# A change to a kernel

A Trainium2 kernel in raw Bass. Each change is traced through the code before it is run; then its result is given, and at the end why.

## The inputs

From the reference program:

~~~python
D_MODEL = 1024
BATCH = 1
SEQ = 256
DEPTH = 1
PLE_DIM = 256
D_POOL = 512
POOL_WINDOWS = (2, 4, 8, 16)
N_POOL_GROUPS = len(POOL_WINDOWS)
POOL_GROUP = D_POOL // N_POOL_GROUPS
D_ATTN = D_MODEL - D_POOL
N_HEADS = 8
HEAD_DIM = D_ATTN // N_HEADS
MOBA_BLOCK = 256
MOBA_TOPK = 3
Q_CHUNK = 32
NUM_BUCKETS = 32
MAX_DISTANCE = 128
D_FF = 2816
CONV_WIDTH = 3
EPS = 1e-6
D_IN = D_POOL + 3 * D_ATTN
DEPTH_2 = 2
N_MEM = 256
N_MIXERS = 3
HEAD_DIM_2 = 64
MIX_HEADS = 12
MIX_WIDTH = MIX_HEADS * HEAD_DIM_2
XA_HEADS = 4
XA_WIDTH = XA_HEADS * HEAD_DIM_2
OUT_IN = MIX_WIDTH + XA_WIDTH
ROPE_THETA = 500000.0
ROT_DIM = HEAD_DIM_2 // 4
LN_EPS = 1e-5
RMS_EPS = 1e-6
DEEPNORM_ALPHA = (2.0 * DEPTH_2) ** 0.25
DEEPNORM_BETA = (8.0 * DEPTH_2) ** -0.25
NSA_KV_HEADS = 4
NSA_GROUP = MIX_HEADS // NSA_KV_HEADS
NSA_KV_WIDTH = NSA_KV_HEADS * HEAD_DIM_2
CMP_LEN = 32
CMP_STRIDE = 16
CMP_HIDDEN = 128
SEL_BLOCK = 64
SEL_TOPK = 16
WINDOW = 512
NSA_QBLOCK = 32
MLA_Q_RANK = 256
def setup_inputs(seed=0):
    out = dict(first_inputs(seed))
    for name, value in second_inputs(seed + 1).items():
        if name != "x":
            out[name + "_2"] = value
    return out
def setup_inputs(seed=0):
    import zlib
    import numpy as np
    out = dict(_drawn_inputs(seed))
    spreads = {}
    factors = {'conv_b': 3.584,
     'nsa_cmp_pe_2': 6.227,
     'mla_q_norm_2': 8.0,
     'mla_kv_norm_2': 8.0,
     'moe_b_grp_2': 6.314,
     'moe_b_exp_2': 8.0}
    for name, (base, spread) in spreads.items():
        noise = np.random.default_rng([zlib.crc32(name.encode()), seed]).standard_normal(out[name].shape)
        drawn = base * np.exp(spread * noise) if base else spread * noise
        out[name] = __import__('jax').numpy.asarray(drawn.astype(out[name].dtype))
    for name, factor in factors.items():
        out[name] = (out[name] * factor).astype(out[name].dtype)
    return out
~~~

## The kernel

This version passes the check below. Parts that the changes do not touch are left out, as marked.

~~~python
from contextlib import ExitStack
import numpy as np
import concourse.bass as bass
from concourse import mybir
F32 = mybir.dt.float32
F32R = mybir.dt.float32r
I32 = mybir.dt.int32
ALU = mybir.AluOpType
ACT = mybir.ActivationFunctionType
AX = mybir.AxisListType
T, D = 256, 1024
KC = 8
# ... lines 13 to 17 left out
LOGITS_AT = (0, 108)
# ... lines 19 to 30 left out
def constants():
    ident = np.eye(128, dtype=np.float32)
# ... lines 33 to 62 left out
C_ID, C_MASK, C_COK, C_INV, C_CNT, C_RANK, C_UP, C_ONE, C_IOTA = 0, 128, 384, 414, 438, 502, 506, 634, 762
# ... lines 64 to 68 left out
NEAR = 4
NHALF = 19
class Banks:
    def __init__(self, psum, full, evac):
        self.psum, self.full_sem, self.evac_sem = psum, full, evac
        self.fills, self.drains, self.at, self.turn, self.size = [0] * 8, [0] * 8, {}, 0, {}
        self.turn_side = 0
    def plan(self, stage, n, banks, own=True):
        self.size[stage] = n
        for i in range(n):
            b = banks[i % len(banks)]
            self.at[stage, i] = (b, self.fills[b], self.drains[b])
            self.fills[b] += own
            self.drains[b] += 1
    def work(self, stage, n, own=True):
# ... lines 84 to 88 left out
    def ap(self, stage, i):
        return self.psum[self.at[stage, i][0]]
# ... lines 91 to 93 left out
    def full(self, stage, i):
        b, f, _ = self.at[stage, i]
        return self.full_sem[b], f + 1
    def sem_full(self, stage, i):
        return self.full_sem[self.at[stage, i][0]]
    def sem_empty(self, stage, i):
        return self.evac_sem[self.at[stage, i][0]]
    def empty(self, stage, i):
        b, _, d = self.at[stage, i]
        return self.evac_sem[b], d + 1
# ... lines 104 to 114 left out
class Tally:
    def __init__(self):
        self.n = 0
    def next(self):
        self.n += 1
        return self.n
def build(nc, ins, out, const, onehot, scratch):
    ctx = ExitStack()
    with ctx:
        def sb(name, shape, dt=F32):
            return ctx.enter_context(nc.sbuf_tensor(name, shape, dt))
        def sem(name):
            return ctx.enter_context(nc.semaphore(name))
        s_cst, s_mem, s_early, s_small, s_bias, s_p, s_out = (
            sem(f"s_{n}") for n in ("cst", "mem", "early", "small", "bias", "p", "out"))
        s_xin = [sem(f"s_xin{t}") for t in range(2)]
# ... lines 131 to 134 left out
        s_hi = sem("s_hi")
        s_act, s_dve = sem("s_act"), sem("s_dve")
        s_sq, s_ssq = sem("s_sq"), sem("s_ssq")
        s_var, s_rstd = sem("s_var"), sem("s_rstd")
        s_z = sem("s_z")
        s_x = [sem(f"s_x{t}") for t in range(2)]
        s_id = sem("s_id")
        s_gain = sem("s_gain")
        s_first = sem("s_first")
# ... lines 144 to 160 left out
        psum = [ctx.enter_context(nc.psum_tensor(f"ps{i}", [128, 512], F32)) for i in range(8)]
        B = Banks(psum, [sem(f"s_full{i}") for i in range(8)], [sem(f"s_evac{i}") for i in range(8)])
        slots = []
# ... lines 164 to 171 left out
        with ExitStack() as same:
            hTr, yTr = (same.enter_context(nc.sbuf_tensor(n, [128, KC, T], F32R)) for n in ("hTr", "yTr"))
# ... lines 174 to 183 left out
        gains = [gain_rows[:, i * D:i * D + D] for i in range(2)]
# ... lines 185 to 206 left out
        ident = cst[:, C_ID:C_ID + 128]
# ... lines 208 to 211 left out
        def sm(n):
            a = small[:, sm_at[0]:sm_at[0] + n]
            sm_at[0] += n
            return a
# ... lines 216 to 225 left out
        rows = ar(128)
# ... lines 227 to 270 left out
        turned, middle = ring[:, 0:512], ring[:, 512:1024]
# ... lines 272 to 294 left out
        sq, rstd = sm(8), sm(4)
# ... lines 296 to 307 left out
        gmax = sm(10)
        lncols = sm(32).rearrange("p (i w k) -> p i w k", i=2, w=2)
        wsum = sm(40).rearrange("p (i n) -> p i n", i=2)
        pick = sm(32).rearrange("p (t g j) -> p t g j", t=2, g=4)
        gate = sm(32).rearrange("p (t n) -> p t n", t=2)
        most = sm(1)[0:1, :]
        most_i = sm(1).bitcast(I32)[0:1, :]
        pos = sm(32)
        tmp_all = sm(384)
        tmp4 = [tmp_all[:, a:a + 96] for a in range(0, 384, 96)]
        sgt = ang.rearrange("p k n -> p (k n)").rearrange("p (t n) -> p t n", t=2)
        hs = sm(2)
        hid = sm(120).rearrange("p (k n) -> p k n", k=2)
        kcB_all = sm(180)
        kcB = kcB_all.rearrange("p (a c q n) -> p a c q n", a=2, c=3, q=2)
        cms = sm(48).rearrange("p (q h) -> p q h", q=4)
# ... lines 324 to 329 stand in the diff
        beaten = tmp_all[:, 0:240].rearrange("p (g j d) -> p g j d", g=10, j=4)
        place = tmp_all[:, 240:280].rearrange("p (t g j) -> p t g j", t=2, g=5)
        soft = tmp_all[:, 280:320].rearrange("p (g j) -> p g j", j=4)
        shift = tmp_all[:, 320:360].rearrange("p (t n) -> p t n", t=2)
        shifted = tmp_all[:, 0:160].rearrange("p (k n) -> p k n", k=KC)
# ... lines 335 to 339 left out
        def cols(w, kc, n0, n):
            return (lambda a: a[:, 0:kc * n].rearrange("p (c n) -> p c n", c=kc),
                    w[:, n0:n0 + n].rearrange("(c p) n -> p c n", p=128))
        w_in, w_up, w_down, w_n = ins["w_in"][0], ins["w_up"][0], ins["w_down"][0], ins["nsa_w_in_2"][0]
        w_m, w_kv, w_o2 = ins["mla_w_in_2"][0], ins["mem_w_kv_2"], ins["w_out_2"]
        units, piece, name_of = [], [], {}
        def unit(name, parts, m=0, n=0):
            u = len(units)
            name_of[name] = u
            before = units[u - 3]["parts_so_far"] if u >= 3 else 0
            units.append(dict(parts=parts, parts_so_far=before + len(parts), pieces=(len(piece), len(piece) + n)))
            for j in range(n):
                piece.append((u, j, m))
        def by_cols(name, w, n0, n):
            unit(name, [cols(w, KC, n0, n)], 2 * n, KC // 2)
        def half_k(w, h, n):
            return (lambda a: a[:, h * 4 * n:(h + 1) * 4 * n].rearrange("p (c n) -> p c n", c=4),
                    w[h * 512:h * 512 + 512, 0:n].rearrange("(c p) n -> p c n", p=128))
# ... lines 358 to 364 stand in the diff
        memory_units(0)
        for c in range(2):
            by_cols(f"out{c}", ins["w_out"][0], c * 512, 512)
        memory_units(1)
        for u in range(NJ // 2):
            unit(f"up{u}", [(lambda a, gv=gv: a[:, 0:4096].rearrange("p (c n) -> p c n", c=8)[:, :, gv * 256:gv * 256 + 256],
                             w_up[:, gv * DFF + u * 256:gv * DFF + u * 256 + 256].rearrange("(c p) n -> p c n", p=128))
                            for gv in range(2)], 1024, 4)
        for u in range(6):
            n = min(4, NJ - 4 * u)
            unit(f"dn{u}", [(lambda a, n=n: a[:, 0:n * 1024].rearrange("p (c n) -> p c n", c=n),
                             w_down[u * 512:u * 512 + n * 128, :].rearrange("(c p) n -> p c n", p=128))], 1024, n)
        unit("ple", [(lambda a: a[:, 0:2048].rearrange("p (c n) -> p c n", c=2),
                      ins["w_ple"][0].rearrange("(c p) n -> p c n", p=128))])
        for c in range(2):
            by_cols(f"pg{c}", ins["w_ple_gate"][0], c * 512, 512)
# ... lines 381 to 401 left out
        def first_piece(name):
            return units[name_of[name]]["pieces"][0]
# ... lines 404 to 421 left out
        def x_block(t, k, of):
            at = (k % NEAR * (KC // NEAR) + k // NEAR) * 128
            return of[:, t, at:at + 128]
        def logit_block(i, k):
            at = (i * KC + k) * 20 - LOGITS_AT[i]
            return wge[:, :, :, :].rearrange("p i k n -> p (i k n)")[:, at:at + 128]
        def hidden_rows(p, f):
            if p == 7:
                return slice(f * 128, f * 128 + 128)
            return slice(f // 2 * 256 + f % 2, f // 2 * 256 + 256, 2)
# ... lines 432 to 441 left out
            loads = sum(1 for m in range(96) if m % NHALF == n % NHALF)
            return s_wh[n % NHALF], 16 * (i * loads + n // NHALF + 1)
        def half_done(n):
            return 2 * (n // 4) + n % 4 // 2 + 1
        def last_use(*places):
# ... lines 447 to 452 stand in the diff
            B.side(stage, 1)
        for stage in ("q", "k", "v"):
            B.work(stage, 2, own=False)
        B.side("memT", 4)
        settled = {}
        def attention_tiles(a, jobs, pairs):
            settled[a] = list(B.drains)
            B.plan(f"t{a}", jobs, [4, 5])
            B.plan(f"o{a}", pairs, [6, 7] if a else [6], own=False)
            if a == 0:
                B.plan("kv0", 2, [7])
# ... lines 464 to 466 left out
        for stage, n in (("mk1", 1), ("h2a", 2), ("mv1", 2), ("h2b", 2)):
# ... lines 468 to 479 left out
        for stage, n in (("kc", 6), ("ks", 3), ("ch0", 1), ("ch1", 1), ("qt", 3), ("cc0", 1), ("cc1", 1), ("kt", 1), ("cs", 2),
                         ("kw", 3), ("xq", 1), ("pt", 6)):
# ... lines 482 to 496 left out
        for stage, n in (("cq", 1), ("ck", 1)):
# ... lines 498 to 507 left out
        def pair_jobs(heads, make, p0=0):
# ... lines 509 to 560 left out
        def sync_program(e):
# ... lines 562 to 564 left out
            def consumed(name):
                if name in stage_of:
                    return B.full(*stage_of[name])
                return s_cut, units[name_of[name]]["pieces"][1]
            names = list(name_of)
            def load(name, wait=True):
                u = name_of[name]
                if wait and u >= 3:
                    e.wait_ge(*consumed(names[u - 3]))
                for dst, src in units[u]["parts"]:
                    e.dma_start(dst(slots[u % 3]), src).then_inc(s_w[u % 3], 16)
# ... lines 576 to 587 stand in the diff
                    src = src[0].rearrange("k (j p) -> (k j) p", p=128)
                else:
                    src = src[0].rearrange("(j p) -> j p", p=128)
                e.dma_start(rows[at:at + view, :], src).then_inc(s_early, 16)
                at += view
            e.dma_start(relx[0:32, :], ins["rel_bias"]).then_inc(s_early, 16)
            e.dma_start(oh[0:33, :], onehot).then_inc(s_early, 16)
            for k in range(2):
                e.dma_start(pes[16 * k:16 * k + 16, :],
                            ins["nsa_cmp_pe_2"][0, k].rearrange("(c q) d -> c (q d)", q=2)).then_inc(s_early, 16)
            pcol = ins["positions_2"].rearrange("a t -> t a")
            for t in range(2):
                e.dma_start(posi[:, t:t + 1], pcol[t * 128:t * 128 + 128, :]).then_inc(s_early, 16)
            e.dma_start(posi[0:NCMP, 2:3], pcol[31:256:16, :], allow_slow_non_contiguous=True).then_inc(s_early, 16)
            load("in1")
            e.dma_start(mem, ins["mem_2"][0].rearrange("(t p) d -> p t d", p=128)).then_inc(s_mem, 16)
            for name in ("in2", "in3", "mk0"):
                load(name)
            e.wait_ge(*B.empty("rb", 0))
            e.dma_start(scratch, rb[0:8, :].unsqueeze(1).broadcast_to([8, 16, 384])).then_inc(s_bias, 16)
            for i in range(2):
                for j in range(2):
                    k, half = slice(4 * j, 4 * j + 4), slice(512 * j, 512 * j + 512)
                    e.dma_start(wge[:, i, k, 0:4], ins["moe_w_grp_2"][i, half, :].rearrange("(p c) n -> p c n", c=NEAR)).then_inc(s_ln, 16)
                    e.dma_start(wge[:, i, k, 4:20], ins["moe_w_exp_2"][i, half, :].rearrange("(p c) n -> p c n", c=NEAR)).then_inc(s_ln, 16)
                e.dma_start(bge[:, i, 0:4], ins["moe_b_grp_2"][i].partition_broadcast(128)).then_inc(s_small, 16)
                e.dma_start(bge[:, i, 4:20], ins["moe_b_exp_2"][i].partition_broadcast(128)).then_inc(s_small, 16)
                e.dma_start(w2c[:, i, :], ins["nsa_cmp_w2_2"][0, i]).then_inc(s_small, 16)
            e.dma_start(wpool, ins["w_pool"][0].rearrange("g c d -> c g d")).then_inc(s_small, 16)
# ... lines 617 to 622 left out
            e.wait_ge(*B.full("h2a", 1))
            e.wait_ge(*B.full("h2b", 1))
            e.dma_start(pin, ins["p"][0, 0].rearrange("(t p) d -> p t d", p=128)).then_inc(s_p, 16)
            for i in range(2):
                for w, name in enumerate(("ln_g_2", "ln_b_2")):
                    e.dma_start(lncols[:, i, w, :].rearrange("p (j c) -> p j c", c=NEAR),
                                ins[name][i, 0].rearrange("(j p c) -> p j c", p=128, c=NEAR)).then_inc(s_ln, 16)
# ... lines 630 to 637 left out
            def expert_loads(i, held, after):
                s = s_m[i]
                for n in range(NHALF):
                    if i == 0 and n == 1:
                        e.wait_ge(*B.full("qt", 2))
                    elif i == 0 and n == 2:
                        e.wait_ge(*consumed(held[0]))
                    elif i == 0 and n == 4:
                        e.wait_ge(*B.full("pt", 5))
# ... lines 647 to 650 left out
                    elif i == 1 and n == 5:
                        e.wait_ge(*B.full("mt5", 1))
# ... lines 653 to 660 left out
                    elif n == 18:
                        e.wait_ge(*B.full(f"lg{i}1", 0))
# ... lines 663 to 707 left out
        def tensor_program(e):
            before = {}
            def claim(stage, i):
                sem_, n = B.free(stage, i)
                if n:
                    e.wait_ge(sem_, n)
                return B.ap(stage, i)
            def await_empty(*stages):
                for stage in stages:
                    for sem_, n in B.all_empty(stage):
                        e.wait_ge(sem_, n)
            def keep_on(bank, n, width=256):
                for _ in range(n):
                    e.matmul(bank[:, 0:width], ident, mask if width == 256 else ident, start=True, stop=True)
            def turn_row(stage, i0, t, src):
                for c in range(2):
                    bk = claim(stage, i0 + c)
                    for q in range(4):
                        kc = 4 * c + q
                        ins_ = e.transpose(bk[:, q * 128:q * 128 + 128], src[:, t, kc * 128:kc * 128 + 128], ident)
                    ins_.then_inc(B.sem_full(stage, i0 + c))
            def turn_cols(stage, src, c0, chunks, step=128):
                for c in range(0, chunks, 2):
# ... lines 731 to 735 left out
                    ins_.then_inc(B.sem_full(stage, c // 2))
            def memory_weights(name):
                return slot_of(name)[:, 0:KC * 256].rearrange("p (c n) -> p c n", c=KC)
            def mem_k(i):
# ... lines 740 to 746 left out
                ins_.then_inc(B.sem_full(f"mk{i}", 0))
            def mem_v(i):
                e.wait_ge(*loaded(f"mv{i}"))
                wv = memory_weights(f"mv{i}")
                for t in range(2):
# ... lines 752 to 755 left out
                    ins_.then_inc(B.sem_full(f"mv{i}", t))
            def memory_beside(i, step):
# ... lines 758 to 767 left out
                if step == 3:
                    ins_.then_inc(B.sem_full("kv0", i))
# ... lines 770 to 773 left out
            def cut(p):
                e.wait_ge(s_cut, p + 1)
                return [a[:, 0:piece[p][2]] for a in pieces[p % 4]]
            def tok3_steps(bks, pair, n, p0, steps, each=2, rows=None):
                for j in steps:
                    pc = cut(p0 + j)
                    for t in range(2):
                        if rows and j == 0:
                            for stage, i in rows[t]:
                                e.wait_ge(*B.empty(stage, i))
                        for q in range(each):
                            c = each * j + q
                            ins_ = three(bks[t][:, 0:n], [a[:, c, t * 128:t * 128 + 128] for a in pair],
                                         [a[:, q * n:q * n + n] for a in pc], c == 0, c == KC - 1)
                        ins_.then_inc(s_pc)
            def two_banks(stage, i0):
                return [claim(stage, i0 + t) for t in range(2)]
            def tok3(stage, i0, pair, n, p0, rows=None):
# ... lines 792 to 800 stand in the diff
                            for q in range(2):
                                o = q * n + chunk(c, h)
                                ins_ = three(bks[c][:, h * 256:h * 256 + 256], [a[:, o:o + 128] for a in pc],
                                             [a[:, 2 * j + q, :] for a in pair], j == 0 and q == 0 and h == 0,
                                             j == 3 and q == 1 and h == 1, True)
                        ins_.then_inc(s_pc)
            def pairs(c, h):
                return (2 * c + h) * 128
            def out_proj(stage, pair, p0, rows=None):
                tok3(stage, 0, pair, 512, p0, rows)
                bks = [claim(stage, 2 + t) for t in range(2)]
                for t in range(2):
                    for j in range(4):
                        pc = cut(p0 + 4 + j)
                        for q in range(2):
                            ins_ = three(bks[t][:, :], [a[:, 2 * j + q, t * 128:t * 128 + 128] for a in pair],
# ... lines 817 to 821 left out
            def attention(a):
# ... lines 823 to 826 left out
                for u in range(n + 4):
# ... lines 828 to 841 left out
                    if u == 4:
                        if a == 1:
                            await_empty("pt")
                        keep_on(psum[7], (0, 7, 3)[a])
                    if 3 <= u <= n + 2:
                        for i in (2 * u - 6, 2 * u - 5):
# ... lines 848 to 853 left out
                            ins_.then_inc(B.sem_full(f"t{a}", i))
# ... lines 855 to 858 left out
                    if u >= 4:
                        two = jobs[2 * u - 8:2 * u - 6]
                        t = two[0]["t"]
                        if t == 0:
                            claim(f"o{a}", two[0]["pair"])
                        ob = B.ap(f"o{a}", two[0]["pair"])
                        for i in (2 * u - 8, 2 * u - 7):
                            e.wait_ge(*B.empty(f"t{a}", i))
                        mm = [[(j["v"][q][s], Tr[j["J"] % 4][:, o * 128:o * 128 + 128]) for o, (q, s) in enumerate(j["todo"])]
                              + j.get("extra", []) for j in two]
                        for o in range(len(mm[0])):
                            for j, m in zip(two, mm):
                                hp = j["half"] * 64
                                ins_ = e.matmul(ob[hp:hp + 64, t * 128:t * 128 + 128], *m[o], start=(o == 0),
# ... lines 873 to 887 stand in the diff
            e.wait_ge(s_relx, 1)
            e.matmul(bk[0:8, 0:384], relx[0:33, :], oh[0:33, :], start=True, stop=True).then_inc(B.sem_full("rb", 0))
            bk = claim("pe", 0)
            e.transpose(bk[:, 0:32], pes[0:32, :], ident[0:32, 0:32]).then_inc(B.sem_full("pe", 0))
            feat3("q", 0, h1, 512, pairs, first_piece("in1"))
            e.wait_ge(s_mem, 16)
            for t in range(2):
                turn_row("memT", 2 * t, t, mem)
            feat3("k", 0, h1, 512, pairs, first_piece("in2"))
            tok3("v", 0, h1, 512, first_piece("in3"))
            await_empty("memT")
            attention(0)
            e.wait_ge(s_small, 16 * 7)
            for g in range(4):
                bk = claim("mix", g)
                e.wait_ge(s_mix, g + 1)
                e.matmul(bk[:, 0:256], wpool[:, g, :], uT[:, g, :], start=True, stop=True).then_inc(B.sem_full("mix", g))
            await_empty("o0", "mix")
            out_proj("out", (yTr, hTr), first_piece("out0"))
            mem_k(1)
            e.wait_ge(s_z, 3)
            turn_row("h2a", 0, 0, z)
            mem_v(1)
            e.wait_ge(s_z, 4)
            turn_row("h2b", 0, 1, z)
            keep_on(psum[4], 6)
            await_empty("h2a", "h2b")
# ... lines 915 to 920 left out
            ins_.then_inc(B.sem_full("p", 0))
# ... lines 922 to 943 left out
            await_empty("p")
            wv = slot_of("ple")[:, 0:2048].rearrange("p (c n) -> p c n", c=2)
            for o in range(4):
# ... lines 947 to 954 left out
                ins_.then_inc(B.sem_full("ple", o))
# ... lines 956 to 964 left out
            e.matmul(bk[:, 0:80], cst[:, C_ONE:C_ONE + 128], tmp_all[:, 160:240], start=True, stop=True).then_inc(B.sem_full("gw", 0))
            tok3("n", 2, h1, 512, first_piece("n2"))
            tok3("n", 4, h1, 512, first_piece("n0"))
            for i in range(4):
                e.wait_ge(*B.empty("n", i))
            def turn_compressed(i):
# ... lines 971 to 977 left out
                ins_.then_inc(B.sem_full("kc", i))
            def hidden(kv):
# ... lines 980 to 984 left out
                ins_.then_inc(B.sem_full(f"ch{kv}", 0))
            def compressed(kv):
                e.wait_ge(*B.empty(f"ch{kv}", 0))
# ... lines 988 to 991 left out
                ins_.then_inc(B.sem_full(f"cc{kv}", 0))
# ... lines 993 to 1003 left out
            await_empty("kc")
# ... lines 1005 to 1017 left out
            ins_.then_inc(B.sem_full("kt", 0))
            tok3_steps(bks, h1, 512, p0, range(2, 4))
            await_empty("qt", "kt")
            for t in range(2):
# ... lines 1022 to 1025 left out
                ins_.then_inc(B.sem_full("cs", t))
# ... lines 1027 to 1033 left out
            for i in range(6, 8):
                e.wait_ge(*B.empty("n", i))
            turn_cols("xq", pjB, 2340 - PJ_B, 1)
            e.wait_ge(s_pcn, 2)
            for c in range(6):
# ... lines 1039 to 1042 left out
                ins_.then_inc(B.sem_full("pt", c))
            await_empty("ks", "kw", "xq", "xh", "cc1")
            attention(1)
            await_empty("o1")
# ... lines 1047 to 1281 left out
            def project(n):
                part, kind = n // 2, n % 2
                for t in range(2):
# ... lines 1285 to 1292 left out
                    ins_.then_inc(B.sem_full(f"mp{n}", t))
            def turn_heads(n):
# ... lines 1295 to 1298 left out
                else:
                    await_empty(f"mp{n}")
                    e.wait_ge(s_kp, 2 * part + 2)
                for hh in range(2):
# ... lines 1303 to 1306 left out
                    ins_.then_inc(B.sem_full(f"mt{n}", hh))
# ... lines 1308 to 1310 left out
            await_empty("cq", "ck")
# ... lines 1312 to 1318 left out
            await_empty("o2")
# ... lines 1320 to 1330 left out
        def vector_program(e):
            before = {}
            own, root, hi, at_branch = Own(s_dve), Tally(), Tally(), {}
            def settle():
                e.wait_ge(s_dve, own.n)
            def evac(stage, i, dst, src, scale=None, full=None):
                e.wait_ge(*(full or B.full(stage, i)))
                if scale is None:
                    e.tensor_copy(dst, src).then_inc(B.sem_empty(stage, i))
                else:
                    e.tensor_scalar(dst, src, scale, None, ALU.mult).then_inc(B.sem_empty(stage, i))
            def low(stage, i, dst, src, high, scale=None):
                e.wait_ge(s_hi, hi.next())
                if scale is None:
                    e.tensor_tensor(dst, src, high.bitcast(F32), ALU.subtract).then_inc(B.sem_empty(stage, i))
                else:
                    e.scalar_tensor_tensor(dst, src, scale, high.bitcast(F32), ALU.mult,
                                           ALU.subtract).then_inc(B.sem_empty(stage, i))
            def cut(p0, p1):
                for p in range(p0, p1):
                    u, j, m = piece[p]
                    phi, plo = pieces[p % 4]
                    e.wait_ge(s_cast, p + 1)
                    e.tensor_tensor(plo[:, 0:m], slots[u % 3][:, j * m:j * m + m], phi[:, 0:m].bitcast(F32),
                                    ALU.subtract).then_inc(s_cut)
            def inverse_root(dst, src, eps, scale):
                e.tensor_scalar(dst, src, scale, eps, ALU.mult, ALU.add).then_inc(s_var)
                e.wait_ge(s_rstd, root.next())
            def turned_low(stage, i0, t, dst):
                for c in range(2):
                    at = (slice(None), slice(4 * c, 4 * c + 4), slice(t * 128, t * 128 + 128))
                    low(stage, i0 + c, dst[1][at], B.ap(stage, i0 + c)[:, :].rearrange("p (c t) -> p c t", c=4), dst[0][at])
            def normed(t, gain_loads, squares):
# ... lines 1364 to 1366 left out
                e.scalar_tensor_tensor(z[:, t, :], x[:, t, :], rstd[:, t:t + 1], gains[0][:, :], ALU.mult,
                                       ALU.mult).then_inc(s_z)
            def add_normed(t, gain_loads, squares):
# ... lines 1370 to 1377 left out
                e.tensor_tensor(x[:, t, :], x[:, t, :], z[:, t, :], ALU.add).then_inc(s_x[t])
            def add_stats(stage, i, t, hf, full):
                half = slice(hf * 512, hf * 512 + 512)
                e.wait_ge(*full)
                e.scalar_tensor_tensor(z[:, t, half], x[:, t, half], ALPHA, B.ap(stage, i)[:, :],
                                       ALU.mult, ALU.add).then_inc(B.sem_empty(stage, i))
                e.wait_ge(*B.empty(stage, i))
                own.step(e.bn_stats(st[:, t, hf, :], z[:, t, half]))
            def variance(t):
# ... lines 1387 to 1389 left out
                e.tensor_scalar(rstd[:, t:t + 1], mvv[:, t, 1:2], 1.0, 1e-5, ALU.mult, ALU.add).then_inc(s_var)
# ... lines 1391 to 1396 left out
            def rooted_norm(t, gain_loads, rooted):
                e.wait_ge(s_g[1], 16 * gain_loads)
                e.wait_ge(s_rstd, rooted)
                for part in (slice(0, 512), slice(512, 1024)) if t and gain_loads == 4 else (slice(0, 1024),):
                    e.scalar_tensor_tensor(x[:, t, part], z[:, t, part], rstd[:, t:t + 1], gains[1][:, part], ALU.mult,
                                           ALU.add).then_inc(s_x[t])
# ... lines 1403 to 1416 left out
            def attention(a, out_dst):
                jobs = attn[a]
                n = len(jobs) // 2
                for u in range(n + 5):
                    if u < n:
                        ms = unit_stats(jobs[2 * u]["J"] // 2)
                        for i in (2 * u, 2 * u + 1):
# ... lines 1424 to 1426 left out
                            if u >= 4:
                                e.wait_ge(*B.full(f"t{a}", i - 8))
# ... lines 1429 to 1436 left out
                    if 3 <= u <= n + 2:
                        i = 2 * u - 5
                        J, w = jobs[i]["J"], 128 * len(jobs[i]["todo"])
                        e.wait_ge(*B.full(f"t{a}", i))
                        if J >= 4:
                            e.wait_ge(s_pv, J - 3)
                        e.tensor_copy(Tr[J % 4][:, 0:w], B.ap(f"t{a}", i)[:, 0:w]).then_inc(B.sem_empty(f"t{a}", i))
                    if 5 <= u and jobs[2 * u - 9]["t"]:
                        p = jobs[2 * u - 9]["pair"]
                        low(f"o{a}", p, hTr[:, out_dst + p, :], B.ap(f"o{a}", p)[:, 0:256], yTr[:, out_dst + p, :])
                    if 1 <= u <= n:
# ... lines 1448 to 1453 left out
                            e.reciprocal(ms[:, 2, 0:2 * nq], ms[:, 1, 0:2 * nq]).then_inc(s_rc)
                        else:
                            own.step(e.reciprocal(ms[:, 2, 0:2 * nq], ms[:, 1, 0:2 * nq]))
                            settle()
                            r4 = ms[:, 2, :].rearrange("p (h q) -> p h q", h=2)
# ... lines 1459 to 1481 stand in the diff
                e.wait_ge(s_cst, 16)
                for k in range(3):
                    ins_ = e.tensor_scalar(ang[:, k, :], inv, posf[:, k:k + 1], None, ALU.mult)
                own.step(ins_)
            def reduced(q, shift):
                settle()
                own.step(e.tensor_scalar(kk_, ang, TWO_PI_INV, shift, ALU.mult, ALU.add))
                settle()
                own.step(e.tensor_scalar(kk_, kk_, MAGIC, None, ALU.add))
                settle()
                own.step(e.tensor_scalar(kk_, kk_, MAGIC, None, ALU.subtract))
                cur = ang
                for part in two_pi_parts():
                    settle()
                    own.step(e.scalar_tensor_tensor(trig[:, q, :, :], kk_, -part, cur, ALU.mult, ALU.add))
# ... lines 1497 to 1524 left out
            e.wait_ge(*B.empty("rows", 0))
# ... lines 1526 to 1541 left out
            for u in range(NJ // 2):
# ... lines 1543 to 1557 left out
                for j in (2 * u, 2 * u + 1):
                    e.wait_ge(s_gl, j + 1)
                    g = gbs[j % 3]
                    e.tensor_tensor(g, g, B.ap("up", j)[:, 256:512], ALU.mult).then_inc(B.sem_empty("up", j))
# ... lines 1562 to 1587 left out
            e.wait_ge(*B.empty("ple", 3))
            def gated(t, hf):
                half = slice(hf * 512, hf * 512 + 512)
                e.wait_ge(*B.empty("pg", 2 * hf + t))
# ... lines 1592 to 1615 left out
            e.wait_ge(*B.full("gw", 0))
            sums = B.ap("gw", 0)[:, 0:80].rearrange("p (i w n) -> p i w n", i=2, w=2)
            e.tensor_copy(wsum, sums[:, :, 0, :])
            e.tensor_tensor(bge[:, :, :], sums[:, :, 1, :], bge[:, :, :], ALU.add).then_inc(B.sem_empty("gw", 0))
# ... lines 1620 to 1625 left out
            for t in range(2):
                e.wait_ge(*B.empty("n", 2 + t))
# ... lines 1628 to 1633 left out
            for t in range(2):
                e.wait_ge(*B.empty("n", t))
                e.wait_ge(*B.empty("n", 4 + t))
# ... lines 1637 to 1641 left out
            e.wait_ge(*B.empty("cc0", 0))
# ... lines 1643 to 1841 left out
            def few_tokens(i, s):
# ... lines 1843 to 1860 left out
                def keep_down(p):
                    e.wait_ge(s["gv"], 2 * p + 2)
                    for hf in range(2):
                        part = slice(hf * 512, hf * 512 + 512)
                        e.wait_ge(s["y0"], 2 * p + hf + 1)
                        e.scalar_tensor_tensor(y_parts[1][:, part], psum[2 + hf][:, :], slot_gate[:, p:p + 1],
                                               y_parts[0][:, part].bitcast(F32), ALU.mult,
                                               ALU.subtract).then_inc(s["y1"])
# ... lines 1869 to 1880 left out
                for p in range(8):
# ... lines 1882 to 1887 left out
                    if p == 7:
                        for t in range(2):
                            e.wait_ge(s["rh"], t + 1)
                            e.scalar_tensor_tensor(res_parts[1][:, t, :], x[:, t, :], ALPHA, res_parts[0][:, t, :].bitcast(F32),
                                                   ALU.mult, ALU.subtract).then_inc(s["rl"])
# ... lines 1893 to 1905 left out
            def many_tokens(i, s):
                gates(i)
                for t in range(2):
                    e.tensor_scalar(x[:, t, :], x[:, t, :], rstd[:, t:t + 1], None, ALU.mult).then_inc(s["yx"])
# ... lines 1910 to 1934 left out
            for n, w in enumerate((256, 128)):
                e.tensor_scalar(rsm[:, n, :], sqm[:, n, :], 1.0 / w, 1e-6, ALU.mult, ALU.add).then_inc(s_var)
                root.next()
            e.wait_ge(s_rstd, root.n)
# ... lines 1939 to 1946 left out
            e.wait_ge(*B.full("cq", 0))
# ... lines 1948 to 1950 left out
            ins_.then_inc(B.sem_empty("cq", 0))
# ... lines 1952 to 1954 left out
            def project(n):
# ... lines 1956 to 1959 left out
                if part == 2:
                    e.wait_ge(*B.full("mt0", 1))
                evac(f"mp{n}", 1, qk[:, 1, :, :], B.ap(f"mp{n}", 1)[:, 0:384].rearrange("p (h d) -> p h d", h=4))
                for t in range(2):
                    e.wait_ge(*B.empty(f"mp{n}", t))
# ... lines 1965 to 1997 left out
        def scalar_program(e):
# ... lines 1999 to 2002 left out
            def evac(stage, i, dst, src, scale=None, full=None):
                e.wait_ge(*(full or B.full(stage, i)))
                if scale is None:
                    e.copy(dst, src).then_inc(B.sem_empty(stage, i))
                else:
                    e.mul(dst, src, scale).then_inc(B.sem_empty(stage, i))
            def high(stage, i, dst, src, scale=None, full=None):
                e.wait_ge(*(full or B.full(stage, i)))
                if scale is None:
                    e.copy(dst, src).then_inc(s_hi)
                else:
                    e.mul(dst, src, scale).then_inc(s_hi)
            def turned_high(stage, i0, t, dst):
                for c in range(2):
                    at = (slice(None), slice(4 * c, 4 * c + 4), slice(t * 128, t * 128 + 128))
                    high(stage, i0 + c, dst[at], B.ap(stage, i0 + c)[:, :].rearrange("p (c t) -> p c t", c=4))
# ... lines 2019 to 2026 stand in the diff
                        e.wait_ge(s_pc, 2 * (p - 4) + 2)
                    e.copy(pieces[p % 4][0][:, 0:m], slots[u % 3][:, j * m:j * m + m]).then_inc(s_cast)
            def row_squares(t):
                e.activation(z[:, t, :], x[:, t, :], ACT.Square, accum_out=sq[:, t:t + 1]).then_inc(s_sq)
            def half_squares(stage, i, t, hf):
                n = squares.next()
                e.wait_ge(*B.empty(stage, i))
# ... lines 2034 to 2037 left out
            def attention(a, out_dst):
                jobs = attn[a]
                n = len(jobs) // 2
                for u in range(n + 5):
                    if 3 <= u <= n + 2:
                        i = 2 * u - 6
                        J, w = jobs[i]["J"], 128 * len(jobs[i]["todo"])
                        e.wait_ge(*B.full(f"t{a}", i))
                        if J >= 4:
                            e.wait_ge(s_pv, J - 3)
                        e.copy(Tr[J % 4][:, 0:w], B.ap(f"t{a}", i)[:, 0:w]).then_inc(B.sem_empty(f"t{a}", i))
# ... lines 2049 to 2052 left out
                    if u < n:
                        ms = unit_stats(jobs[2 * u]["J"] // 2)
                        for i in (2 * u, 2 * u + 1):
# ... lines 2056 to 2058 left out
                            if u >= 4:
                                e.wait_ge(*B.full(f"t{a}", i - 8))
                            for q, (lq, kk, w, mk) in enumerate(j["S"]):
                                c, m = slice(q * 256, q * 256 + w), j["half"] * nq + q
# ... lines 2063 to 2066 left out
                    if a == 0 and 3 <= u <= 6:
                        cast(first_piece("out0") + u - 3, first_piece("out0") + u - 2)
                    if a == 0 and u in (4, 9):
                        i = u // 9
                        evac("kv0", i, (mv if i else mkT)[:, 0, :, :], B.ap("kv0", i)[:, :].rearrange("p (c t) -> p c t", c=2))
# ... lines 2072 to 2081 stand in the diff
                evac(stage, 0, dst[:, 0:2, :], B.ap(stage, 0)[:, :].rearrange("p (c t) -> p c t", c=2),
                     -0.125 if stage == "q" else None, used(p0 + 3, 0))
                if stage == "q":
                    for t in range(2):
                        evac("memT", 2 * t, memT[:, 0:4, t * 128:t * 128 + 128],
# ... lines 2087 to 2090 left out
            e.wait_ge(s_id, 16)
            e.activation(table, ident[:, 0:1], ACT.Exp)
            evac("v", 0, vt[:, 0, :], B.ap("v", 0)[:, :], None, used(p0 + 3, 0))
            attention(0, 4)
            e.wait_ge(*B.empty("rows", 0))
# ... lines 2096 to 2112 left out
            for u in range(NJ // 2):
# ... lines 2114 to 2126 left out
                for j in (2 * u, 2 * u + 1):
                    e.wait_ge(*B.empty("up", j))
# ... lines 2129 to 2146 left out
            for i in range(4):
                t, hf = i % 2, i // 2
                e.wait_ge(*(used(p0 + 3, t) if hf == 0 else (s_pc, 2 * p0 + (16 if t else 9))))
                e.activation(sgm[:, t, hf * 512:hf * 512 + 512], B.ap("pg", i)[:, :],
                             ACT.Sigmoid).then_inc(B.sem_empty("pg", i))
# ... lines 2152 to 2162 left out
            def hidden(kv):
                e.wait_ge(*B.full(f"ch{kv}", 0))
# ... lines 2165 to 2167 left out
                e.activation(hid[:, kv, :], b[:, 0:60], ACT.Silu, bias=hs[:, kv:kv + 1]).then_inc(B.sem_empty(f"ch{kv}", 0))
# ... lines 2169 to 2172 left out
            for kv in range(2):
                X = kvX[kv]
                for c in range(0, 5, 2):
                    i = 3 * kv + c // 2
                    m, lo = min(2, 5 - c), 1 if c == 0 else 0
                    e.wait_ge(*B.full("kc", i))
# ... lines 2179 to 2182 left out
                    ins_.then_inc(B.sem_empty("kc", i))
# ... lines 2184 to 2195 left out
            for i in (6, 7):
                e.wait_ge(*B.empty("n", i))
# ... lines 2198 to 2212 left out
            def experts(i):
# ... lines 2214 to 2218 left out
                for j in range(2):
                    for t in range(2):
                        m, half = slice(128 * j, 128 * j + 128), x[:, t, 512 * j:512 * j + 512]
                        if j == 0:
                            e.wait_ge(s_x[t], 4 + 2 * i)
                            e.wait_ge(s_rstd, 9 + 6 * i + t)
                        e.mul(as_rows(x_hi[:, t, :])[:, :, m], by_rows(half), rstd[:, t:t + 1]).then_inc(s_xh)
# ... lines 2226 to 2235 left out
            def few_tokens(i, s):
# ... lines 2237 to 2256 left out
                for p in range(8):
# ... lines 2258 to 2261 left out
                    if p == 7:
                        e.wait_ge(s["rs"], 1)
                        for t in range(2):
                            e.mul(res_parts[0][:, t, :], x[:, t, :], ALPHA).then_inc(s["rh"])
                        e.copy(ident_r, ident).then_inc(s["rh"])
# ... lines 2267 to 2274 left out
                    e.copy(turned, psum[1][:, :]).then_inc(s["ht"])
# ... lines 2276 to 2312 left out
            def project(n):
                part, kind = n // 2, n % 2
                qk = qks[kind][part % 2]
                if part == 2:
                    e.wait_ge(*B.full(f"mt{n - 4}", 1))
# ... lines 2318 to 2320 left out
                for t in range(2):
                    e.wait_ge(*B.full(f"mp{n}", t))
                    b4 = B.ap(f"mp{n}", t)[:, :].rearrange("p (h d) -> p h d", h=4)
                    e.copy(qk[:, t, :, 0:64], b4[:, :, 0:64])
                    e.copy(vm[:, t, 4 * part:4 * part + 4, :], b4[:, :, 64:128]).then_inc(B.sem_empty(f"mp{n}", t))
# ... lines 2326 to 2351 left out
        def pool_program(e):
            before = {}
            root, at_branch = Tally(), {}
            def gain(i, row):
                e.dma_start(gains[i][:, :], row.partition_broadcast(128)).then_inc(s_g[i], 16)
            def inverse_root(dst):
                e.wait_ge(s_var, root.next())
                e.drain()
                e.tensor_tensor(dst, dst, half_pow[:, 0:dst.shape[-1]], ALU.pow).then_inc(s_rstd)
# ... lines 2361 to 2366 left out
                    P = unit_probs(U, nq, w)
                    e.drain()
                    e.tensor_tensor(P, P, unit_stats(U)[:, 2, 0:2 * nq].unsqueeze(2).broadcast_to([128, 2 * nq, w]),
                                    ALU.mult).then_inc(s_nm, 2)
            e.drain()
# ... lines 2372 to 2378 stand in the diff
                e.wait_ge(sem_, n)
            e.wait_ge(s_cst, 16)
            for g in range(4):
                src = uT[:, g, :]
                for k in range(g + 1):
# ... lines 2384 to 2388 left out
                    e.tensor_tensor(dst[:, sh:T], src[:, sh:T], src[:, 0:T - sh], ALU.add)
# ... lines 2390 to 2395 left out
                e.tensor_tensor(uT[:, g, :], src, uT[:, g, :], ALU.subtract).then_inc(s_mix)
# ... lines 2397 to 2404 left out
            e.wait_ge(s_z, 4)
            gain(1, ins["g_ffn_post"][0])
            for j in range(NJ):
                e.wait_ge(s_h2h, j + 1)
                e.drain()
                e.tensor_tensor(h2l[:, j, :], gbs[j % 3], h2h[:, j, :].bitcast(F32), ALU.subtract).then_inc(s_h2)
            for t in range(2):
                inverse_root(rstd[:, 2 + t:3 + t])
            def norm_gains(i):
# ... lines 2414 to 2416 left out
                for w, name in enumerate(("ln_g_2", "ln_b_2")):
                    e.dma_start(z[0:128:32, w, :], ins[name][i, 0].partition_broadcast(4)).then_inc(s_r, 16)
                for w, name in enumerate(("ln_g_2", "ln_b_2")):
                    e.dma_start(gains[w][0:128:32, :], ins[name][i, 1].partition_broadcast(4)).then_inc(s_g[w], 16)
            e.wait_ge(s_x[1], 2)
            e.wait_ge(*B.empty("pe", 0))
# ... lines 2423 to 2463 left out
            for part in range(3):
                for t in range(2):
                    if part == 2:
                        e.wait_ge(*B.full("mt1", 1))
# ... lines 2468 to 2536 left out
~~~

## The check

Each version is built for the chip and then run in the instruction-level simulator with its race detector on. The run must end, and the outputs must be finite and agree with the reference within bounds. A version can fail by a data race, a semaphore race, a deadlock, NaN or inf, wrong values, a read of memory that it has not written, or a refusal by the build. The simulator fills memory that was never written with NaN and refuses most reads of bytes that still belong to an earlier tile. The race detector takes semaphore waits and drains, with what follows from them, as order. Queue order serves between TensorE's matmuls and transposes, except in the row-tile case below; on another engine it does not order a compute instruction's write after an earlier compute instruction's read, whatever the distance. It also counts as data races, when nothing orders them, two engines on one PSUM bank and 32-partition quadrant, reads included; two matmuls from different row tiles of one tiling mode into one bank and quadrant; and two Pool instructions in which different Q7 cores both read or both write the same 16 partitions, the cores being counted from each operand's start partition. A wait on an engine's compute instruction covers its earlier compute instructions. Most reads of SBUF or PSUM bytes last written under another tensor's name are refused, padding included.

## Change 1, to the kernel above

~~~diff
--- before.py
+++ after.py
@@ -324,6 +324,7 @@
         sqm = sm(4).rearrange("p (n t) -> p n t", n=2)
         rsm = sm(4).rearrange("p (n t) -> p n t", n=2)
         slot_gate = sm(8)
+        first_gain = sm(8)
         scores = kcB_all[:, 0:100].rearrange("p (g w) -> p g w", w=10)
         def rivals(o):
             return bass.AP(kcB_all.tensor, kcB_all.offset + o, [list(kcB_all.ap[0]), [10, 10], [1, 4], [1, 3]])
@@ -358,7 +359,8 @@
         def memory_units(i):
             unit(f"mk{i}", [cols(w_kv[i], KC, 0, 256)])
             unit(f"mv{i}", [cols(w_kv[i], KC, 256, 256)])
-        first_half = half_k(w_in, 0, 512)
+        first_quarters = [(lambda a, h=h: a[:, h * 1024:h * 1024 + 1024].rearrange("p (c n) -> p c n", c=2),
+                           w_in[h * 256:h * 256 + 256, 0:512].rearrange("(c p) n -> p c n", p=128)) for h in range(2)]
         unit("in0", [half_k(w_in, 1, 512)], 1024, 4)
         for c in range(1, 4):
             by_cols(f"in{c}", w_in, c * 512, 512)
@@ -447,6 +449,7 @@
             return max(half_done(n) for n in range(96 - NHALF, 96) if n % NHALF in places)
         def block_done(kind, p):
             return 2 * BLOCKS.index((kind, p)) + 2
+        B.plan("g0", 1, [5])
         B.work("h1", 4)
         B.work("u", 2, own=False)
         for stage in ("rows", "rb", "pe"):
@@ -576,12 +579,13 @@
             e.dma_start(x[:, 0, :], ins["x"][0, 0:128, :]).then_inc(s_xin[0], 16)
             e.dma_start(x[:, 1, :], ins["x"][0, 128:256, :]).then_inc(s_xin[1], 16)
             e.dma_start(ident, const[:, 0:128]).then_inc(s_id, 16)
-            e.dma_start(gains[0][:, :], ins["g_mix_pre"][0].partition_broadcast(128)).then_inc(s_gain, 16)
-            e.dma_start(first_half[0](slots[0]), first_half[1]).then_inc(s_first, 16)
+            e.dma_start(rows[0:8, :], ins["g_mix_pre"][0].rearrange("(j p) -> j p", p=128)).then_inc(s_gain, 16)
+            for dst, src in first_quarters:
+                e.dma_start(dst(slots[0]), src).then_inc(s_first, 16)
             load("in0")
             e.dma_start(cst[:, 128:C_ALL], const[:, 128:C_ALL]).then_inc(s_cst, 16)
-            at = 0
-            for name, view in (("g_mix_pre", 8), ("g_ffn_pre", 8), ("pool_scale", 4), ("mla_q_norm_2", 2),
+            at = 8
+            for name, view in (("g_ffn_pre", 8), ("pool_scale", 4), ("mla_q_norm_2", 2),
                                ("mla_kv_norm_2", 1), ("conv_w", 66), ("conv_b", 22)):
                 src = ins[name]
                 if name == "conv_w":
@@ -792,9 +796,12 @@
                 tok3_steps(two_banks(stage, i0), pair, n, p0, range(4), rows=rows)
             def row_tiles(stage):
                 return [[(stage, 2 * t + c) for c in range(2)] for t in range(2)]
-            def feat3(stage, i0, pair, n, chunk, p0):
+            def feat3(stage, i0, pair, n, chunk, p0, turned=None):
                 bks = [claim(stage, i0 + c) for c in range(2)]
                 for j in range(4):
+                    if turned and j % 2 == 0:
+                        for t in range(2):
+                            e.wait_ge(*B.empty(turned, j + t))
                     pc = cut(p0 + j)
                     for c in range(2):
                         for h in range(2):
@@ -873,15 +880,25 @@
                                                 stop=(o == len(m) - 1))
                         ins_.then_inc(s_pv, 2)
             e.wait_ge(s_id, 16)
-            for t in range(2):
-                e.wait_ge(s_z, t + 1)
-                turn_row("h1", 2 * t, t, z)
-            keep_on(psum[7], 11, 128)
-            await_empty("h1")
+            e.wait_ge(s_gain, 16)
+            bk = claim("g0", 0)
+            e.transpose(bk[:, 0:8], rows[0:8, :], ident[0:8, 0:8]).then_inc(B.sem_full("g0", 0))
+            keep_on(psum[6], 5, 128)
+            for c in range(2):
+                for t in range(2):
+                    bk = claim("h1", 2 * c + t)
+                    if c == 0:
+                        e.wait_ge(s_z, t + 1)
+                    for q in range(4):
+                        kc = 4 * c + q
+                        ins_ = e.matmul(bk[:, q * 128:q * 128 + 128], x[:, t, kc * 128:kc * 128 + 128], z[:, t, 0:128],
+                                        start=True, stop=True)
+                    ins_.then_inc(B.sem_full("h1", 2 * c + t))
+            keep_on(psum[7], 8, 128)
             h1 = (hTr, yTr)
-            feat3("u", 0, h1, 512, pairs, first_piece("in0"))
+            feat3("u", 0, h1, 512, pairs, first_piece("in0"), "h1")
             e.wait_ge(s_cst, 16)
-            e.wait_ge(s_early, 16 * 14)
+            e.wait_ge(s_early, 16 * 13)
             bk = claim("rows", 0)
             e.transpose(bk[:, 0:NROWS], rows[0:NROWS, :], ident[0:NROWS, 0:NROWS]).then_inc(B.sem_full("rows", 0))
             bk = claim("rb", 0)
@@ -1459,23 +1476,33 @@
                             e.tensor_tensor(r4, r4, gates, ALU.mult).then_inc(s_rc)
                     if a == 0 and 4 <= u <= 7:
                         cut(first_piece("out0") + u - 4, first_piece("out0") + u - 3)
+            e.wait_ge(s_id, 16)
             for t in range(2):
                 e.wait_ge(s_sq, t + 1)
-                e.tensor_scalar(rstd[:, t:t + 1], sq[:, t:t + 1], 1.0 / D, 1e-6, ALU.mult, ALU.add).then_inc(s_var)
-            e.wait_ge(s_gain, 16)
-            for t in range(2):
-                e.wait_ge(s_xin[t], 16)
-                e.wait_ge(s_rstd, root.next())
-                e.scalar_tensor_tensor(z[:, t, :], x[:, t, :], rstd[:, t:t + 1], gains[0][:, :], ALU.mult,
-                                       ALU.mult).then_inc(s_z)
-            turned_low("h1", 0, 0, (hTr, yTr))
+                inverse_root(rstd[:, t:t + 1], sq[:, t:t + 1], 1e-6, 1.0 / D)
+                e.tensor_scalar(z[:, t, 0:128], ident, rstd[:, t:t + 1], None, ALU.mult).then_inc(s_z)
+                if t == 0:
+                    evac("g0", 0, first_gain, B.ap("g0", 0)[:, 0:8])
+            e.wait_ge(*B.empty("g0", 0))
+            def gained_low(c, t):
+                e.wait_ge(s_hi, hi.next())
+                for q in range(4):
+                    kc, at = 4 * c + q, slice(t * 128, t * 128 + 128)
+                    ins_ = e.scalar_tensor_tensor(yTr[:, kc, at], B.ap("h1", 2 * c + t)[:, q * 128:q * 128 + 128],
+                                                  first_gain[:, kc:kc + 1], hTr[:, kc, at].bitcast(F32), ALU.mult,
+                                                  ALU.subtract)
+                ins_.then_inc(B.sem_empty("h1", 2 * c + t))
+            gained_low(0, 0)
             cut(0, 1)
-            turned_low("h1", 2, 1, (hTr, yTr))
-            cut(1, 4)
+            gained_low(0, 1)
+            gained_low(1, 0)
+            cut(1, 2)
+            gained_low(1, 1)
+            cut(2, 4)
             def angles():
                 own.step(e.memset(posf, 0.0))
                 settle()
-                e.wait_ge(s_early, 16 * 14)
+                e.wait_ge(s_early, 16 * 13)
                 e.tensor_copy(posf[:, 0:2], posi[:, 0:2])
                 own.step(e.tensor_copy(posf[0:NCMP, 2:3], posi[0:NCMP, 2:3]))
                 settle()
@@ -2019,8 +2046,8 @@
             def cast(p0, p1):
                 for p in range(p0, p1):
                     u, j, m = piece[p]
-                    if p == 0:
-                        e.wait_ge(s_first, 16)
+                    if p < 2:
+                        e.wait_ge(s_first, 16 * p + 16)
                     elif j == (0 if u else 2):
                         e.wait_ge(s_w[u % 3], 16 * units[u]["parts_so_far"])
                     if p >= 4:
@@ -2072,10 +2099,21 @@
             for t in range(2):
                 e.wait_ge(s_xin[t], 16)
                 row_squares(t)
-            turned_high("h1", 0, 0, hTr)
+            e.wait_ge(*B.empty("g0", 0))
+            def gained_high(c, t):
+                e.wait_ge(*B.full("h1", 2 * c + t))
+                for q in range(4):
+                    kc = 4 * c + q
+                    ins_ = e.mul(hTr[:, kc, t * 128:t * 128 + 128], B.ap("h1", 2 * c + t)[:, q * 128:q * 128 + 128],
+                                 first_gain[:, kc:kc + 1])
+                ins_.then_inc(s_hi)
+            gained_high(0, 0)
             cast(0, 1)
-            turned_high("h1", 2, 1, hTr)
-            cast(1, 4)
+            gained_high(0, 1)
+            gained_high(1, 0)
+            cast(1, 2)
+            gained_high(1, 1)
+            cast(2, 4)
             for n, (stage, dst) in enumerate((("u", uT), ("q", qT), ("k", kT))):
                 p0 = first_piece(f"in{n}")
                 cast(p0 + 4, p0 + 8)
@@ -2372,7 +2410,7 @@
             e.memset(half_pow, -0.5)
             for t in range(2):
                 inverse_root(rstd[:, t:t + 1])
-            e.wait_ge(s_early, 16 * 14)
+            e.wait_ge(s_early, 16 * 13)
             e.drain()
             e.memset(relx[32:33, :], 1.0).then_inc(s_relx)
             for sem_, n in B.all_empty("u"):
~~~

### Trace

1. The hunks, in order.
- `first_gain = sm(8)`: 8 more fp32 columns of `small`.
- `first_quarters`: chunks 0..3 of slot 0 are now loaded as two DMAs of 2 chunks each.
- `B.plan("g0", 1, [5])`: a fill and a drain on bank 5, before all other stages.
- Sync: the gain goes to `rows[0:8]` on `s_gain`; both quarters increment `s_first`; the early row loads start at row 8.
- `feat3` gains `turned`, with waits at j = 0 and j = 2.
- TensorE: a gain transpose, keep-on matmuls on banks 6 and 7, and `h1` by matmul of `x` with a diagonal in `z[:, t, 0:128]`; early count 13.
- VectorE: diagonal, `g0` evacuation, `gained_low`, cuts 0 / 1 / 2..3; early count 13.
- ScalarE: `cast` waits on `s_first` at 16 and 32; `gained_high`.
- Pool: early count 13.

2. Early count. The list now has `g_ffn_pre`, `pool_scale`, `mla_q_norm_2`, `mla_kv_norm_2`, `conv_w`, `conv_b`: 6 loads. After it come `relx`, `oh`, two `pes`, two `posi` columns and one strided `posi`: 7. The total is 13, as waited in all three places. Rows 0..7 are covered for the later `rows` transpose by TensorE's own `e.wait_ge(s_gain, 16)`. Starting with `at = 8` keeps the old row layout.

3. Gain columns. `rows[0:8]` holds row j = gain[128j..128j+127]. The transpose puts gain[128j+p] at partition p, column j of bank 5, which is what `first_gain[:, kc:kc + 1]` needs. VectorE evacuates after `B.full("g0", 0)`, value 1. ScalarE waits on `B.empty("g0", 0)`, value 1, before `gained_high`, and VectorE waits on it as well. No read of `first_gain` precedes its write. The capacity of `small` is in a left-out line; growth is 32 bytes per partition.

4. Diagonal. `row_squares(t)` writes all of `z[:, t, :]` and increments `s_sq`. VectorE waits for `s_sq` ≥ t+1, so overwriting `z[:, t, 0:128]` is ordered. `inverse_root` increments `s_var` and waits for `s_rstd` at 1, then 2; Pool waits for `s_var` at 1, then 2. Each `s_var` increment follows the preceding `s_rstd` wait, so there is no cycle. `ident` is covered by the added `s_id` wait.

5. Were needed waits lost with the removed VectorE block? It held `s_gain` and `s_xin[t]`. VectorE no longer reads `gains[0]` there. TensorE reads `x[:, t]` after `s_z` ≥ t+1, which follows VectorE's `s_sq` wait, which follows ScalarE's `s_xin[t]` wait and its read of x. That chain carries the arrival of x.

6. Matmul values. `out[m, n] = sum_p x[p, 128kc+m] * diag[p, n]` gives x[n, 128kc+m] * rstd[n], shape [128,128], four per bank in disjoint columns with `start=True` and `stop=True`. Nothing accumulates across them, so clearing written-bits is harmless. Multiplying by gain per partition gives the normed transpose.

7. High and low order. ScalarE issues (c,t) = (0,0), (0,1), (1,0), (1,1); VectorE uses the same order. `s_hi` reaches 1, 2, 3, 4, and `hi.next()` returns 1, 2, 3, 4. VectorE reads an `h1` bank only after ScalarE's four reads of it, since the last `mul` carries the increment and completes after the earlier ones. One PSUM operand per VectorE instruction is legal; `high` is in SBUF.

8. `feat3("u")`. At j = 0 it waits for h1 tiles 0 and 1, chunks 0..3; j = 1 uses chunks 2 and 3, covered. At j = 2 it waits for tiles 2 and 3, chunks 4..7; j = 3 uses chunks 6 and 7. Could the interleaving deadlock? Tiles 2 and 3 are issued by TensorE before `feat3` starts. ScalarE does cast 0, tiles, cast 1, last tile, cast 2..3, and VectorE mirrors that; the pieces use four buffers, so casts 0..3 need no `s_pc`. No wait points backwards. The bank rotation in `work` is left out, but `claim` waits for the previous drain, bank 5's `g0` included. The keep-on outputs on banks 6 and 7 are read by nobody.

9. Weight quarters. Quarter h fills columns h*1024..h*1024+1023 from weight rows h*256 onwards. Unit `in0` has m = 1024, n = 4, so piece 0 reads columns 0..1023 and piece 1 reads 1024..2047. Addresses match; pieces 2 and 3 come from `half_k(w_in, 1, 512)` under `s_w[0]` ≥ 16.

10. Does `s_first` ≥ 16 prove quarter 0 landed? Sync executes, with no wait between trips, `e.dma_start(dst(slots[0]), src).then_inc(s_first, 16)` for h = 0 and h = 1. Both are in flight on one semaphore, final value 32. ScalarE for p = 0 runs `e.wait_ge(s_first, 16 * p + 16)`, which is ≥ 16. The Trainium skill's DMA page ("Why a DMA increments its semaphore by 16 and not by 1") says the up-to-16 engines finish independently, and that two in-flight DMAs sharing a semaphore let a partial count of one be filled by the other. Quarter 0 may have given 12 and quarter 1 given 4, which meets 16 with part of columns 0..1023 missing.

11. Could something order the two? The same issuing queue is no help: the same page states completion is not FIFO per issuing engine. No `wait_ge(s_first, 16)` stands between the issues on sync. ScalarE's earlier `s_xin`, `s_id`-derived and `g0` waits concern other DMAs, and `s_gain` covers only the gain rows. The wait for p = 1 at 32 needs both and is sound; the wait for p = 0 is not. The old code had one DMA and one value, 16. Neighbouring loads either get a semaphore each (`s_xin[t]`) or are waited at their total (`s_early` at 13 loads, `s_small` at 7).

12. Weighing. The arithmetic, the counts, the `h1` pipeline and the gain path all close. The remaining fault is the intermediate wait for 16 on `s_first`, reachable by either of two unordered DMA increments. This is present in the graph on every schedule, independent of timing. The resulting unordered read of slot 0 by `cast(0, 1)` is its data-race side, but the ambiguous wait comes first. The forecast is a semaphore race report at ScalarE's first cast.

Verdict before the run: it fails with a semaphore race (chance of passing: 9 in 100).

### Result

The version failed with a semaphore race.

~~~text
SemaphoreRace: Activation (I-12491) waits for semaphore $148 s_first >= 16, which can be met by SP (I-56) (incremented it to 16) and also by SP (I-57) (incremented it to 32): on hardware the wait may pass after either.
~~~

## Trying a fix

Step 10 found it: SP's I-56 and I-57 are the two quarter loads, taking s_first to 16 and 32, and Activation's I-12491 waits at 16. Quarter 1 needs a separate count; with no free semaphore, s_mem serves, provided sync holds the mem load until quarter 1 lands.

~~~diff
--- before.py
+++ after.py
@@ -581,6 +581,6 @@
             e.dma_start(ident, const[:, 0:128]).then_inc(s_id, 16)
             e.dma_start(rows[0:8, :], ins["g_mix_pre"][0].rearrange("(j p) -> j p", p=128)).then_inc(s_gain, 16)
-            for dst, src in first_quarters:
-                e.dma_start(dst(slots[0]), src).then_inc(s_first, 16)
+            for (dst, src), landed in zip(first_quarters, (s_first, s_mem)):
+                e.dma_start(dst(slots[0]), src).then_inc(landed, 16)
             load("in0")
             e.dma_start(cst[:, 128:C_ALL], const[:, 128:C_ALL]).then_inc(s_cst, 16)
@@ -605,4 +605,5 @@
             e.dma_start(posi[0:NCMP, 2:3], pcol[31:256:16, :], allow_slow_non_contiguous=True).then_inc(s_early, 16)
             load("in1")
+            e.wait_ge(s_mem, 16)
             e.dma_start(mem, ins["mem_2"][0].rearrange("(t p) d -> p t d", p=128)).then_inc(s_mem, 16)
             for name in ("in2", "in3", "mk0"):
@@ -908,5 +909,5 @@
             e.transpose(bk[:, 0:32], pes[0:32, :], ident[0:32, 0:32]).then_inc(B.sem_full("pe", 0))
             feat3("q", 0, h1, 512, pairs, first_piece("in1"))
-            e.wait_ge(s_mem, 16)
+            e.wait_ge(s_mem, 32)
             for t in range(2):
                 turn_row("memT", 2 * t, t, mem)
@@ -2048,5 +2049,5 @@
                     u, j, m = piece[p]
                     if p < 2:
-                        e.wait_ge(s_first, 16 * p + 16)
+                        e.wait_ge(s_mem if p else s_first, 16)
                     elif j == (0 if u else 2):
                         e.wait_ge(s_w[u % 3], 16 * units[u]["parts_so_far"])
~~~

s_first then counts only quarter 0. On s_mem the value 16 can come only from quarter 1, because sync issues the mem load after its own wait for 16, and TensorE waits for both at 32. No semaphore is added, and the new wait depends on a DMA alone, so it closes no cycle. The risks are a use of s_mem in a left-out line and a race that the early stop hid. A pass is likely. Chance of passing: 85 in 100.

The patched version passed the check.

The pass confirms that the two loads sharing `s_first` were the fault; the patched version was not run on a chip. The patch cures it and keeps both quarters. A separate count was not strictly needed: a wait on sync for `s_first` at 16 between the two issues would also order the second increment after the first (not run). In exchange, sync's new wait holds `mem` and the later sync loads, `in2` first, until quarter 1 lands. That no semaphore is free, and that `s_mem` has no other use, rests on left-out lines, which the pass does not show.

## Why change 1 failed

A wait must not be met by either of two unordered increments. The message names such a wait, and the Trainium skill's page on DMA gives the mechanism. Before the change, one DMA and one value, 16, on `s_first` protected these lines. An increment that the wait does not count is safe if it is ordered after the wait or after the increments that the wait counts. A chip could be harmed too: `cast(0, 1)` could read weights in slot 0 that have not landed (not run).

The trace in hindsight. Step 10 decided it, and step 11 ruled out the other waits that might have ordered the two DMAs. Recounting gives 6 + 7 = 13 early loads, `s_hi` from 1 to 4, and `h1` tiles 0 and 1 for chunks 0..3. Step 8 rested on the left-out body of `work` for the banks of `h1`, so "read by nobody" did not show that banks 6 and 7 were free of unread tiles. Step 3 left the capacity of `small` open. The patched version keeps the keep-on matmuls, `g0`, `first_gain` and the diagonal path, which settles those doubts for the check only.

To carry over. When one DMA is split into several on the same semaphore, compare each wait with the total that the DMAs in flight together can reach, leaving out any DMA whose increment is ordered after the wait or after the increments that it counts: a wait for less than that total proves no particular part has landed, even if one engine issued them all.
